# A change to a kernel

A Trainium2 kernel in raw Bass. Each change is traced through the code before it is run; then its result is given, and at the end why.

## The inputs

From the reference program:

~~~python
D_MODEL = 1024
BATCH = 1
SEQ = 128
DEPTH = 1
DEC_BATCH = 1
DEC_SEQ = 1024
PAST_LEN = 128
GRID_W = 64
D_FOURIER = 512
N_FOURIER_GROUPS = 8
FOURIER_GROUP = D_FOURIER // N_FOURIER_GROUPS
D_RWKV = D_MODEL - D_FOURIER
HEAD_SIZE = 64
N_RWKV_HEADS = D_RWKV // HEAD_SIZE
DECAY_LORA = 64
ICLR_LORA = 64
GATE_LORA = 128
D_RWKV_IN = 3 * D_RWKV + 2 * DECAY_LORA + 2 * ICLR_LORA + GATE_LORA
D_IN = D_FOURIER + D_RWKV_IN
D_FF = 2816
N_MOD = 9
RMS_EPS = 1e-6
GN_EPS = 64e-5
kernel_name = 'hybrid_fnet_rwkv7_diffusion_step'
_drawn_inputs = setup_inputs
def setup_inputs(seed: int = 0) -> dict:
    key = jax.random.key(seed)
    ks = jax.random.split(key, 32)
    f32 = jnp.float32
    def nrm(k, shape, s):
        return jax.random.normal(k, shape, f32) * s
    def unif(k, shape, lo, hi):
        return jax.random.uniform(k, shape, f32, lo, hi)
    L = DEPTH
    st_shape = (DEC_BATCH, DEPTH, N_RWKV_HEADS, HEAD_SIZE, HEAD_SIZE)
    return {
        'x_prompt': nrm(ks[0], (BATCH, SEQ, D_MODEL), 1.0),
        'x_sample': nrm(ks[1], (DEC_BATCH, DEC_SEQ, D_MODEL), 1.0),
        'state_fwd': nrm(ks[2], st_shape, 0.5),
        'state_bwd': nrm(ks[3], st_shape, 0.5),
        'c': nrm(ks[4], (DEC_BATCH, D_MODEL), 1.0),
        'c_ctx': nrm(ks[5], (D_MODEL,), 1.0),
        'w_mod': nrm(ks[6], (L, D_MODEL, N_MOD * D_MODEL), 0.5 * D_MODEL ** -0.5),
        'b_mod': nrm(ks[7], (L, N_MOD * D_MODEL), 0.02),
        'norm_g': 1.0 + nrm(ks[8], (L, 3, D_MODEL), 0.05),
        'ffn_w_gate': nrm(ks[9], (L, 2, D_MODEL, D_FF), D_MODEL ** -0.5),
        'ffn_w_up': nrm(ks[10], (L, 2, D_MODEL, D_FF), D_MODEL ** -0.5),
        'ffn_w_down': nrm(ks[11], (L, 2, D_FF, D_MODEL), D_FF ** -0.5),
        'w_in': nrm(ks[12], (L, D_MODEL, D_IN), D_MODEL ** -0.5),
        'shift_mu': unif(ks[13], (L, D_RWKV_IN), 0.2, 0.8),
        'decay_w0': unif(ks[14], (L, 2, D_RWKV), -6.0, -1.0),
        'decay_w2': nrm(ks[15], (L, 2, DECAY_LORA, D_RWKV), 0.5 * DECAY_LORA ** -0.5),
        'iclr_a0': nrm(ks[16], (L, 2, D_RWKV), 0.1),
        'iclr_a2': nrm(ks[17], (L, 2, ICLR_LORA, D_RWKV), 0.5 * ICLR_LORA ** -0.5),
        'gate_g2': nrm(ks[18], (L, GATE_LORA, D_RWKV), GATE_LORA ** -0.5),
        'k_k': 0.85 + nrm(ks[19], (L, D_RWKV), 0.05),
        'k_a': 1.0 + nrm(ks[20], (L, D_RWKV), 0.05),
        'r_k': nrm(ks[21], (L, D_RWKV), 0.1),
        'ln_x_w': 1.0 + nrm(ks[22], (L, D_RWKV), 0.05),
        'ln_x_b': nrm(ks[23], (L, D_RWKV), 0.02),
        'w_out': nrm(ks[24], (L, D_MODEL, D_MODEL), D_MODEL ** -0.5),
        'final_norm': 1.0 + nrm(ks[25], (D_MODEL,), 0.05),
    }
def setup_inputs(seed=0):
    import zlib
    import numpy as np
    out = dict(_drawn_inputs(seed))
    spreads = {}
    factors = {'state_fwd': 8.0, 'state_bwd': 8.0, 'ln_x_w': 8.0, 'ln_x_b': 34.479}
    for name, (base, spread) in spreads.items():
        noise = np.random.default_rng([zlib.crc32(name.encode()), seed]).standard_normal(out[name].shape)
        drawn = base * np.exp(spread * noise) if base else spread * noise
        out[name] = jnp.asarray(drawn.astype(out[name].dtype))
    for name, factor in factors.items():
        out[name] = (out[name] * factor).astype(out[name].dtype)
    return out
~~~

## The kernel

This version passes the check below. Parts that the changes do not touch are left out, as marked.

~~~python
from contextlib import ExitStack
from itertools import count
import numpy as np
import concourse.bass as bass
from concourse import mybir
ALU = mybir.AluOpType
ACT = mybir.ActivationFunctionType
F32 = mybir.dt.float32
F32R = mybir.dt.float32r
BF16 = mybir.dt.bfloat16
P = 128
D = 1024
KD = D // P
TS = 1024
TP = 128
T = TS + TP
NT = T // P
NC = 3
CW = T // NC
# ... lines 20 to 22 left out
GROUPS = FF // P // 2
# ... lines 24 to 31 left out
RMS_EPS = 1e-6
# ... lines 33 to 38 left out
C_ID, C_MASK, C_ONE, C_BLK, C_CLS = 0, 128, 384, 512, 640
# ... lines 40 to 61 left out
class Steps:
    def __init__(self, sem, names):
        self.sem, self.names, self.n = sem, list(names), 0
        self.count = {name: i + 1 for i, name in enumerate(self.names)}
        assert len(self.count) == len(self.names)
    def did(self, name, ins):
        assert self.names[self.n] == name, (self.names[self.n], name)
        self.n += 1
        ins.then_inc(self.sem, 1)
    def wait(self, eng, name):
        eng.wait_ge(self.sem, self.count[name])
class Stage:
    def __init__(self, nc):
        self.nc, self.sems, self.ctx = nc, [], ExitStack()
    def sem(self, name):
        s = self.ctx.enter_context(self.nc.semaphore(name))
        self.sems.append(s)
        return s
# ... lines 80 to 99 left out
        lo, hi = max(a, c * CW), min(b, (c + 1) * CW)
# ... lines 101 to 109 left out
        pe_t = Steps(pe_s, ["prm", "bias"] + [f"x{n}" for n in range(2 * NT)])
        dve_t = Steps(dve_s, ["prm", "bias"] + [f"x{n}" for n in range(0, 2 * NT, 2)])
        act_t = Steps(act_s, [f"x{n}" for n in range(1, 2 * NT, 2)])
        rows = [(io["c"], "c"), (io["c_ctx"].rearrange("(a n) -> a n", a=1), "c_ctx"),
                (io["norm_g"].rearrange("l i n -> (l i) n"), "norm_g"),
                (io["final_norm"].rearrange("(a n) -> a n", a=1), "final_norm"), (io["shift_mu"], "shift_mu"),
                (io["decay_w0"].rearrange("l i n -> (l i) n"), "w0"), (io["iclr_a0"].rearrange("l i n -> (l i) n"), "a0"),
                (io["k_k"], "k_k"), (io["k_a"], "k_a"), (io["r_k"], "r_k"), (io["ln_x_w"], "ln_w"), (io["ln_x_b"], "ln_b")]
# ... lines 118 to 167 left out
def mod_stage(nc, io, sb):
    SLOTS = 3
    with Stage(nc) as st, nc.psum_tensor("md_ps", [P, 4, 512], F32) as ps, \
# ... lines 171 to 173 left out
        c_zero, c_ready, summed, copied = st.sem("c_zero"), st.sem("c_ready"), st.sem("summed"), st.sem("copied")
        turned, quad_copied, own, done = st.sem("turned"), st.sem("quad_copied"), st.sem("own"), st.sem("done")
        wsrc = io["w_mod"].rearrange("l (k p) n -> p (l k) n", p=P)
        with st.block() as block:
# ... lines 178 to 190 left out
            def _(act):
                act.wait_ge(c_zero, 1)
                for s, name in enumerate(("c", "c_ctx")):
                    at, n = PRM[name]
# ... lines 195 to 215 left out
            def _(dve):
# ... lines 217 to 241 left out
                at, n = PRM["norm_g"]
                steps.did("sc", dve.tensor_scalar(mv[:, :, 1, :], mv[:, :, 1, :], 1.0, None, ALU.add))
                steps.wait(dve, "sc")
                for i in range(3):
                    m = mod[:, (3 * i + 1) * KD:(3 * i + 2) * KD, :]
                    last = dve.tensor_tensor(m, m, sb["prm"][:, at + i * KD:at + (i + 1) * KD].unsqueeze(2)
                                             .to_broadcast([P, KD, 2]), ALU.mult)
                steps.did("g", last)
# ... lines 250 to 269 stand in the diff
            return self.sb["prm"][:, at:at + 1]
        return self.sb["mod"][:, (3 * self.i + 1) * KD + k, s:s + 1]
    def shift(self, k, s):
# ... lines 273 to 339 stand in the diff
                                                                     rstd, ALU.mult, ALU.mult))
                continue
# ... lines 342 to 355 stand in the diff
    x = sb["x"]
    with Stage(nc) as st, nc.psum_tensor(f"ff_ps{f}", [P, 8, 512], F32) as ps, \
            nc.sbuf_tensor(f"ff_raw{f}", [P, RAW, D], F32) as raw, nc.sbuf_tensor(f"ff_whi{f}", [P, UNITS, D], F32R) as w_hi, \
            nc.sbuf_tensor(f"ff_wlo{f}", [P, UNITS, D], F32R) as w_lo, \
            nc.sbuf_tensor(f"ff_s{f}", [P, 4, CW], F32) as buf, nc.sbuf_tensor(f"ff_n{f}", [P, 2, T], F32) as tmp, \
            nc.sbuf_tensor(f"ff_uhi{f}", [P, 2, T], F32R) as hid_hi, nc.sbuf_tensor(f"ff_ulo{f}", [P, 2, T], F32R) as hid_lo, \
# ... lines 362 to 368 stand in the diff
        gate_free, up_free, down_free = st.sem("gate_free"), st.sem("up_free"), st.sem("down_free")
        hid_hi_s, hid_lo_s = st.sem("hid_hi_s"), st.sem("hid_lo_s")
        TILES, DOWNS = 2 * NC, NC * KD
        def unit_src(g, u):
            if u in (D0, D1):
                return io["ffn_w_down"][0, f, bass.ds((g * 2 + (u - D0)) * P, P), :]
# ... lines 375 to 379 left out
        with st.block() as block:
            @block.sync
            def _(sp):
                for u in range(RAW):
                    sp.dma_start(unit_dst(raw, u, u), unit_src(0, u)).then_inc(raw_in[u], 16)
                def rest(g):
                    for u in range(RAW, UNITS):
                        sp.wait_ge(w_lo_s, g * UNITS + (u - RAW + 1))
                        sp.dma_start(unit_dst(raw, u, u % RAW), unit_src(g, u)).then_inc(raw_in[u % RAW], 16)
                with sp.Fori(0, GROUPS - 1) as g:
                    rest(g)
                    for u in range(RAW):
                        sp.wait_ge(w_lo_s, g * UNITS + (u + RAW + 1))
                        sp.dma_start(unit_dst(raw, u, u), unit_src(g + 1, u)).then_inc(raw_in[u], 16)
# ... lines 394 to 404 stand in the diff
                            if c == 0:
                                pe.wait_ge(w_lo_s, g * UNITS + (u + 1))
                            pe.wait_ge(free, g * TILES + (t + 1))
                            for k in range(KD):
                                ks = slice(k * P, (k + 1) * P)
                                last = mm3(pe, ps[:, base + t % 2, 0:CW], w_hi[:, u, ks], w_lo[:, u, ks],
                                           h_hi[:, k, cols], h_lo[:, k, cols], k == 0, k == KD - 1)
                            last.then_inc(done, 1)
                    for n in range(DOWNS):
                        c, o = n // KD, n % KD
                        if n == 0:
                            pe.wait_ge(w_lo_s, g * UNITS + UNITS)
                        if o == 0:
                            pe.wait_ge(hid_lo_s, g * TILES + (NC + c + 1))
                        pe.wait_ge(down_free, g * DOWNS + (n + 1))
                        for m in range(2):
                            os = slice(o * P, (o + 1) * P)
                            cols = slice(c * CW, (c + 1) * CW)
# ... lines 423 to 432 stand in the diff
                def split(g, u):
                    act.wait_ge(raw_in[u % RAW], (g * 2 + (u // RAW + 1)) * 16)
                    act.activation(w_hi[:, u, :], raw[:, u % RAW, :], ACT.Copy).then_inc(w_hi_s, 1)
                def hidden(g, t):
                    act.wait_ge(gate_done, g * TILES + (t + 1))
                    act.wait_ge(up_free, g * TILES + (t + 1))
                    act.activation(silu[:, t % 2, :], ps[:, t % 2, 0:CW], ACT.Silu).then_inc(gate_free, 1)
                    m, c = t // NC, t % NC
                    act.wait_ge(up_free, g * TILES + (t + 3))
# ... lines 442 to 466 stand in the diff
            @block.vector
            def _(dve):
                dve.sem_inc(up_free, 2)
                def split(g, u):
                    dve.wait_ge(w_hi_s, g * UNITS + (u + 1))
                    dve.tensor_tensor(w_lo[:, u, :], raw[:, u % RAW, :], w_hi[:, u, :].bitcast(F32), ALU.subtract)\
                       .then_inc(w_lo_s, 1)
                def hidden(g, t):
                    m, c = t // NC, t % NC
                    dve.wait_ge(gate_free, g * TILES + (t + 3))
                    dve.wait_ge(up_done, g * TILES + (t + 1))
                    dve.tensor_tensor(hid[:, t % 2, :], ps[:, 2 + t % 2, 0:CW], silu[:, t % 2, :], ALU.mult)\
                       .then_inc(up_free, 1)
                    dve.wait_ge(hid_hi_s, g * TILES + (t + 1))
                    dve.tensor_tensor(hid_lo[:, m, c * CW:(c + 1) * CW], hid[:, t % 2, :],
                                      hid_hi[:, m, c * CW:(c + 1) * CW].bitcast(F32), ALU.subtract).then_inc(hid_lo_s, 1)
                def update(g, n):
                    c, o = n // KD, n % KD
                    dve.wait_ge(down_done, g * DOWNS + (n + 1))
                    for s, a, b in parts(c):
                        xs = x[:, o, c * CW + a:c * CW + b]
                        last = dve.scalar_tensor_tensor(xs, ps[:, 4 + n % 4, a:b],
                                                        sb["mod"][:, (3 * (2 * f) + 2) * KD + o, s:s + 1], xs,
# ... lines 490 to 516 stand in the diff
def project_stage(nc, io, sb, h_hi, h_lo, zd, u):
    RAW = 2
    with Stage(nc) as st, nc.psum_tensor("pj_ps", [P, 8, 512], F32) as ps, \
            nc.sbuf_tensor("pj_raw", [P, RAW, D], F32) as raw, nc.sbuf_tensor("pj_whi", [P, 2, D], F32R) as w_hi, \
# ... lines 521 to 527 stand in the diff
        z_copied, shifted, own, mu_s, z_free = st.sem("z_copied"), st.sem("shifted"), st.sem("own"), st.sem("mu_s"), st.sem("z_free")
        wsrc = io["w_in"][0].rearrange("(k p) n -> p k n", p=P)
        NU = NP
        PAIRS, LAST = NZ // 2, NZ - 1
        ADDS = 6
        TILES = NZ + NU
# ... lines 534 to 537 left out
        with st.block() as block:
            @block.sync
            def _(sp):
# ... lines 541 to 554 left out
                for n in range(2 * AHEAD, NZ):
                    store(n, n % 2)
                    if n + 4 < TILES:
                        sp.wait_ge(w_lo_s, n + 3)
                        load(sp, n + 4, n % 2)
                sp.wait_ge(z_out[0], 16 * (PAIRS + 1))
# ... lines 561 to 580 stand in the diff
                    tile(n, n % 2)
            @block.scalar
            def _(act):
                act.sem_inc(chunk_free, 2 * NC)
                def z_tile(i, b):
                    act.wait_ge(z_free, i + 1)
                    for c in range(NC):
                        act.wait_ge(chunk_done, i * NC + (c + 1))
                        act.activation(z[:, b, c * CW:(c + 1) * CW], ps[:, 4 * b + c, 0:CW], ACT.Copy).then_inc(chunk_free, 1)
# ... lines 590 to 601 stand in the diff
                        upper(i * 2 + b + 2, b, (i + 2) * 16)
                for n in range(2 * PAIRS, TILES):
# ... lines 604 to 613 left out
            def _(dve):
                dve.sem_inc(z_free, 2)
                at, _n = PRM["shift_mu"]
# ... lines 617 to 625 left out
                def lower(i, b):
                    dve.wait_ge(w_hi_s, i + 1)
                    dve.tensor_tensor(w_lo[:, b, :], raw[:, b, :], w_hi[:, b, :].bitcast(F32), ALU.subtract).then_inc(w_lo_s, 1)
                def z_tile(i, b, stored):
# ... lines 630 to 641 left out
                    for n, (dst, src, j) in enumerate(adds):
                        dve.wait_ge(own, i * ADDS + (n + 1))
                        ins = dve.scalar_tensor_tensor(dst, src, m[:, j:j + 1], dst, ALU.mult, ALU.add)
                        if n < ADDS - 1:
                            ins.then_inc(own, 1)
                        else:
# ... lines 648 to 659 stand in the diff
                with dve.Fori(1, PAIRS) as i:
                    for b in range(2):
                        z_tile(i * 2 + b, b, i * 16)
                        lower(i * 2 + (b + 2), b)
                z_tile(LAST, LAST % 2, 16 * PAIRS)
                for n in range(2 * PAIRS + 2, TILES):
                    lower(n, n % 2)
def fourier_stage(nc, io, sb, u, md):
    H = TS // 2
    HT = H // P
    with Stage(nc) as st, nc.psum_tensor("fo_ps", [P, 8, 512], F32) as ps, \
            nc.sbuf_tensor("fo_f", [P, 2, 256], F32) as feat, nc.sbuf_tensor("fo_eo", [P, 2, NP, H], F32) as eo, \
            nc.sbuf_tensor("fo_t", [P, HT, 2, NP, P], F32) as f, nc.sbuf_tensor("fo_fp", [P, NP, 256], F32) as fp, \
# ... lines 673 to 679 left out
        pe_t = Steps(st.sem("pe_s"), ["p0", "p1", "h"] + TOK + ["prompt", "mid"] + [f"{n}{j}" for j in range(NP) for n in "SC"])
        dve_t = Steps(st.sem("dve_s"), ["zero", "first", "e", "o"] + [n for n in TOK if n[0] == "e"] + ["mid"] +
                      [f"{n}{j}" for j in range(NP) for n in ("plus", "minus")])
        act_t = Steps(st.sem("act_s"), ["p0", "p1", "h"] + [n for n in TOK if n[0] == "o"] + ["prompt"] +
                      [f"S{j}" for j in range(NP)])
        with st.block() as block:
# ... lines 686 to 698 left out
            def _(pe):
# ... lines 700 to 708 left out
                for n, name in enumerate(TOK):
                    a, t = n // HT, n % HT
                    bank = (3 + n) % 8
# ... lines 712 to 748 left out
                dve_t.did("first", dve.tensor_copy(eo[:, 0, :, 0:1], u[:, :, 0:1]))
# ... lines 750 to 796 left out
        act_t = Steps(st.sem("act_s"), [f"m{k}" for k in range(KD)] + [f"w{o}" for o in range(KD)])
        dve_t = Steps(st.sem("dve_s"), [f"m{k}" for k in range(KD)] + ["w0", "w1"] +
                      [n for o in range(KD) for n in [f"x{o}_{c}" for c in range(NC)] + [f"w{o + 2}"] * (o + 2 < KD)])
        pe_t = Steps(st.sem("pe_s"), [f"o{o}_{c}" for o in range(KD) for c in range(NC)])
# ... lines 801 to 845 left out
                def lower(o):
                    act_t.wait(dve, f"w{o}")
                    dve_t.did(f"w{o}", dve.tensor_tensor(w_lo[:, o % 2, :], raw[:, o % 2, :],
                                                         w_hi[:, o % 2, :].bitcast(F32), ALU.subtract))
# ... lines 850 to 862 left out
    def __init__(self, nc, ctx):
        def sbuf(name, shape, dt=F32):
            return ctx.enter_context(nc.sbuf_tensor("rw_" + name, shape, dt))
        self.lora = sbuf("lora", [P, 3, T])
        self.reset = sbuf("reset", [P, T], BF16)
        self.w2, self.a2, self.g2 = sbuf("w2", [P, P]), sbuf("a2", [P, P]), sbuf("g2", [P, P])
        self.pp = sbuf("pp", [P, 10])
        self.pn = sbuf("pn", [P, 10])
        self.kk = sbuf("kk", [P, T])
        self.sq = sbuf("sq", [P, T])
        self.bonus = sbuf("bonus", [P, T])
        self.inv = sbuf("inv", [P, 2 * NT])
        self.rkv = sbuf("rkv", [P, 3, T])
        self.ar = sbuf("ar", [P, 2, 2, T])
        self.bk = sbuf("bk", [P, 2, NCH, 2, HS])
        self.gr = sbuf("gr", [P, 2, 2, NCH, 2 * HS])
        self.bt = sbuf("bt", [P, 2, NCH, P])
        self.sv = sbuf("sv", [P, 2, 2, NCH, HS])
        wt = sbuf("wt", [P, 2, 2, NCH, HS])
        self.wt = wt[0:HS]
        self.work = sbuf("work", [P, 6144])
        self.pc = sbuf("pc", [P, 2, NCH])
        self.m = sbuf("m", [P, 2, 2, HS])
        self.mp = sbuf("mp", [P, 2, HS])
        self.m0 = sbuf("m0", [P, 2, HS])
        self.st = sbuf("st", [P, 2, HS])
        w = wt[:, :, :, :, :].rearrange("p d h c n -> p (d h c n)")
        g = self.gr[:, :, :, :, :].rearrange("p d h c n -> p (d h c n)")
        self.sw, self.ai = [[w[:, n * T:(n + 1) * T] for n in (m, m + 1)] for m in (0, 2)]
        self.e1, self.e2 = [[g[:, n * T:(n + 1) * T] for n in (m, m + 1)] for m in (0, 2)]
# ... lines 893 to 898 left out
        last = pe.matmul(ps[:, 2 * t:2 * t + 2], x[:, t * P:(t + 1) * P], sb["cst"][:, C_BLK:C_BLK + P:HS],
                         start=True, stop=True)
# ... lines 901 to 903 left out
        last = pe.matmul(ps[:, t * P:(t + 1) * P], wide[:, (c * NC + t) * P:(c * NC + t + 1) * P],
                         sb["cst"][:, C_ID:C_ID + P], start=True, stop=True)
# ... lines 906 to 928 left out
    def __init__(self, st, io, sb, rw, zd, p, ps):
        self.io, self.sb, self.rw, self.zd, self.p, self.ps = io, sb, rw, zd, p, ps
        self.z_in, self.w_in = [st.sem(f"z_in{n}") for n in range(3)], [st.sem(f"w_in{n}") for n in range(2)]
        self.pe_t = Steps(st.sem("prep_pe"), self.ITEMS)
        self.act_t = Steps(st.sem("prep_act"), ["kraw", "sq"] + [x for i in range(NCH) for x in self.act_names(i)])
        self.dve_t = Steps(st.sem("prep_dve"), ["pn", "ka1"] + [x for i in range(NCH) for x in self.dve_names(i)])
# ... lines 935 to 944 left out
        return (self.act_t if name[0] in "wa" else self.dve_t)
# ... lines 946 to 948 left out
        rw, cols = self.rw, bass.ds(self.p * P, P)
# ... lines 950 to 952 left out
        for dst, name, sem in ((rw.w2, "decay_w2", self.w_in[0]), (rw.a2, "iclr_a2", self.w_in[1])):
            sp.dma_start(dst[:, :], self.io[name][0].rearrange("d i n -> (d i) n")[:, cols]).then_inc(sem, 16)
    def pe(self, pe, i):
        rw = self.rw
        for name in self.items(i):
            n = self.ITEMS.index(name)
            if n >= 2:
                before = self.ITEMS[n - 2]
                self.of(before).wait(pe, before)
            bank = self.ps[:, n % 2, :]
            if name == "ss":
                self.act_t.wait(pe, "sq")
                last = head_sums(pe, self.sb, bank, rw.sq[:, :])
            else:
                c = int(name[-1])
                if name[0] in "wa":
                    d, which = int(name[1]), "wa".index(name[0])
                    rows = slice(HS * d, HS * d + HS)
                    pe.wait_ge(self.w_in[which], 16)
                    last = pe.matmul(bank[:, 0:CW], (rw.w2, rw.a2)[which][rows, :], rw.lora[rows, which, c * CW:(c + 1) * CW],
                                     start=True, stop=True)
                else:
                    self.dve_t.wait(pe, "wide")
                    last = spread(pe, self.sb, bank, rw.sq[:, :], c)
            self.pe_t.did(name, last)
# ... lines 978 to 1066 left out
        act_t = Steps(st.sem("act_s"), ["P0", "iP0", "P1", "iP1", "Pp0", "Pp1"])
        dve_t = Steps(st.sem("dve_s"), ["pp"] + [f"{n}{d}" for d in range(2) for n in ("pc", "R", "Lp", "B", "K")] +
                      ["A0", "A1", "bonus"])
# ... lines 1070 to 1118 left out
        pe_t = Steps(st.sem("pe_s"), [x for n in range(2 * NG) for x in ([f"g{n}", f"b{n}"] + [f"v{n}"] * (n < NG))] + ["m0"])
        dve_t = Steps(st.sem("dve_s"), [f"g{n}" for n in range(2 * NG)] + ["m0"])
        act_t = Steps(st.sem("act_s"), [x for n in range(2 * NG) for x in ([f"b{n}"] + [f"v{n}"] * (n < NG))])
# ... lines 1122 to 1194 left out
        tmp = work[0:2 * U, 0:2048].rearrange("p (b i j) -> p b i j", b=2, i=B)
# ... lines 1196 to 1282 left out
        at = rw.bk[0:HS, :, :, :, :].rearrange("p d c b n -> p d c (b n)")
        NB = 2 * U // 8
        pe_t = Steps(st.sem("pe_s"), ["f0", "f1", "w0", "w1"] + [f"z{n}" for n in range(NB)] + [f"u{n}" for n in range(NB)] +
                     [f"a{n}" for n in range(6)])
        dve_t = Steps(st.sem("dve_s"), ["f0", "w0"] + [f"z{n}" for n in range(0, NB, 2)] + [f"u{n}" for n in range(0, NB, 2)] +
                      [f"a{n}" for n in range(0, 6, 2)])
        act_t = Steps(st.sem("act_s"), ["f1", "w1"] + [f"z{n}" for n in range(1, NB, 2)] + [f"u{n}" for n in range(1, NB, 2)] +
                      [f"a{n}" for n in range(1, 6, 2)])
        both = lambda n: dve_t if n % 2 == 0 else act_t
        first = lambda d: slice(0, B) if d == 0 else slice(B, HS)
# ... lines 1293 to 1382 left out
        pe_t = Steps(st.sem("pe_s"), [x for i in range(NCH) for x in (f"S{i}_0", f"S{i}_1", f"M{i}_0", f"Y{i}_0", f"M{i}_1", f"Y{i}_1")] +
                     ["st0", "st1"])
        dve_t = Steps(st.sem("dve_s"), ["zero"] + [x for i in range(NCH) for x in
                                                   [f"S{i}_0", f"S{i}_1"] + [f"M{i}_0", f"M{i}_1"]])
        act_t = Steps(st.sem("act_s"), [f"Y{i}_{d}" for i, d in SD] + ["st0", "st1"])
# ... lines 1388 to 1491 left out
def rw_finish(nc, sb, rw, md, p):
    y, yb, wide, c2 = (rw.work[:, n * T:(n + 1) * T] for n in range(4))
    b3 = lambda t: t.rearrange("p (c n) -> p c n", c=NC)
    pp = lambda n: rw.pp[:, PP[n]:PP[n] + 1]
    inv = rw.mp[:, 0, 0:2 * NT]
    with Stage(nc) as st, nc.psum_tensor(fresh("p_ps"), [P, 8, 512], F32) as ps:
        lo, hi = ps[:, 0:3, 0:CW], ps[:, 3:6, 0:CW]
        pe_t = Steps(st.sem("pe_s"), ["mean", "gate", "var", "rstd"])
# ... lines 1500 to 1565 left out
def mixer(nc, io, sb, zd, md):
    with nc.sbuf_tensor("mx_u", [P, NP, T], F32) as u:
        with nc.sbuf_tensor("h1_hi", [P, KD, T], F32R) as h_hi, nc.sbuf_tensor("h1_lo", [P, KD, T], F32R) as h_lo:
            project_stage(nc, io, sb, h_hi, h_lo, zd, u)
        fourier_stage(nc, io, sb, u, md)
# ... lines 1571 to 1610 stand in the diff
                    sp.wait_ge(copied[0], t + 1)
                    sp.wait_ge(copied[1], t + 1)
                    dst = io["y_sample"][0, t * P:(t + 1) * P, :] if t * P < TS else io["y_prompt"][0, :, :]
                    sp.dma_start(dst, rows[:, t % 4, :]).then_inc(stored[t % 4], 16)
                for n in range(4):
                    sp.wait_ge(stored[n], 16 * len(range(n, NT, 4)))
def program(nc, io, upto=99):
    with ExitStack() as ctx:
        def keep(name, shape, dt=F32):
            return ctx.enter_context(nc.sbuf_tensor(name, shape, dt))
# ... lines 1621 to 1625 left out
        with nc.sbuf_tensor("x", [P, KD, T], F32) as x:
# ... lines 1627 to 1629 left out
            with nc.sbuf_tensor("h0_hi", [P, KD, T], F32R) as h_hi, nc.sbuf_tensor("h0_lo", [P, KD, T], F32R) as h_lo:
# ... lines 1631 to 1634 left out
        with nc.sbuf_tensor("x_again", [P, KD, T], F32) as x:
# ... lines 1636 to 1638 left out
            if upto >= 3:
                with nc.sbuf_tensor("h2_hi", [P, KD, T], F32R) as h_hi, nc.sbuf_tensor("h2_lo", [P, KD, T], F32R) as h_lo:
# ... lines 1641 to 1659 left out
~~~

## The check

Each version is built for the chip and then run in the instruction-level simulator with its race detector on. The run must end, and the outputs must be finite and agree with the reference within bounds. A version can fail by a data race, a semaphore race, a deadlock, NaN or inf, wrong values, a read of memory that it has not written, or a refusal by the build. The simulator fills memory that was never written with NaN and refuses most reads of bytes that still belong to an earlier tile. The race detector takes semaphore waits and drains, with what follows from them, as order. Queue order serves between TensorE's matmuls and transposes, except in the row-tile case below; on another engine it does not order a compute instruction's write after an earlier compute instruction's read, whatever the distance. It also counts as data races, when nothing orders them, two engines on one PSUM bank and 32-partition quadrant, reads included; two matmuls from different row tiles of one tiling mode into one bank and quadrant; and two Pool instructions in which different Q7 cores both read or both write the same 16 partitions, the cores being counted from each operand's start partition. A wait on an engine's compute instruction covers its earlier compute instructions. Most reads of SBUF or PSUM bytes last written under another tensor's name are refused, padding included.

## Change 1, to the kernel above

~~~diff
--- before.py
+++ after.py
@@ -250,20 +250,34 @@
                 steps.did("h0", dve.tensor_scalar(mv[:, 0, 2, :], mv[:, 0, 2, :], 0.5, None, ALU.mult))
                 steps.did("h2", dve.tensor_scalar(mv[:, 2, 2, :], mv[:, 2, 2, :], 0.5, None, ALU.mult))
 class Norm:
-    def __init__(self, st, sb, i, h_hi, h_lo, tmp, inv, ps, banks):
-        self.sb, self.i, self.h_hi, self.h_lo, self.tmp, self.inv, self.ps, self.banks = \
-            sb, i, h_hi, h_lo, tmp, inv, ps, banks
-        ck = [(c, k) for c in range(NC) for k in range(KD)]
+    def __init__(self, st, sb, i, h_hi, h_lo, tmp, inv, ps, stats, banks):
+        self.sb, self.i, self.h_hi, self.h_lo, self.inv, self.ps, self.stats, self.banks = \
+            sb, i, h_hi, h_lo, inv, ps, stats, banks
+        self.sq, self.nrm, self.acc = tmp
         self.final = h_lo is None
-        self.pe_t = Steps(st.sem("norm_pe"), ["sum"] + [f"wide{c}" for c in range(NC)])
-        self.act_t = Steps(st.sem("norm_act"), [f"sq{k}" for k in range(KD)] + ["sqrt"] +
-                           [f"hi{c}_{k}" for c, k in ck if not self.final])
-        names = []
-        for c in range(NC):
-            names += [x for k in range(KD) for x in ([f"n{c}_{k}"] + ([f"lo{c}_{k - 1}"] if k else []))]
-            names += [f"lo{c}_{KD - 1}"]
-        self.dve_t = Steps(st.sem("norm_dve"), [f"acc{k}" for k in range(1, KD)] + ["ms", "inv", "wide"] +
-                           [n for n in names if n[0] == "n" or not self.final])
+        self.pe_t = Steps(st.sem("norm_pe"), [f"{n}{c}" for c in range(NC) for n in ("sum", "wide")])
+        self.act_t = Steps(st.sem("norm_act"), [
+            *self.names("sq", 0, 0, KD), *self.names("sq", 1, 0, KD // 2), "sqrt0", *self.names("sq", 1, KD // 2, KD),
+            *self.hi(0, 0, 3), "sqrt1", *self.hi(0, 3, KD),
+            *[x for k in range(4) for x in (*self.names("sq", 2, 2 * k, 2 * k + 2), *self.hi(1, k, k + 1))],
+            *self.hi(1, 4, 6), "sqrt2", *self.hi(1, 6, KD), *self.hi(2, 0, KD)])
+        self.dve_t = Steps(st.sem("norm_dve"), [
+            *self.names("acc", 0, 1, KD), *self.names("acc", 1, 1, KD // 2), "ms0", *self.names("acc", 1, KD // 2, KD),
+            "inv0", "wide0", *self.chunk(0, 0, 2), "ms1", *self.chunk(0, 2, 4), "inv1", *self.chunk(0, 4, 5), "wide1",
+            *self.chunk(0, 5, KD + 1),
+            *[x for k in range(4) for x in (*self.names("acc", 2, max(1, 2 * k), 2 * k + 2), *self.chunk(1, k, k + 1))],
+            *self.chunk(1, 4, 6), "ms2", *self.chunk(1, 6, 7), "inv2", *self.chunk(1, 7, 8), "wide2",
+            *self.chunk(1, 8, KD + 1), *self.chunk(2, 0, KD + 1)])
+    @staticmethod
+    def names(name, c, first, last):
+        return [f"{name}{c}_{k}" for k in range(first, last)]
+    def hi(self, c, first, last):
+        return [] if self.final else self.names("hi", c, first, last)
+    def chunk(self, c, first, last):
+        out = []
+        for k in range(first, last):
+            out += [f"n{c}_{k}"] * (k < KD) + [f"lo{c}_{k - 1}"] * (k > 0 and not self.final)
+        return out
     def scale(self, k, s):
         if self.final:
             at = PRM["final_norm"][0] + k
@@ -273,67 +287,105 @@
         return self.sb["mod"][:, 3 * self.i * KD + k, s:s + 1]
     def ready(self, eng, c):
         self.dve_t.wait(eng, f"n{c}_{KD - 1}" if self.final else f"lo{c}_{KD - 1}")
-    def temp(self, c, k):
+    def temp(self, t, c, k):
         n = (c * KD + k) % 3
-        return self.tmp[1][:, n * CW:(n + 1) * CW]
-    def bank(self, c):
-        return self.banks[(c + 1) % len(self.banks)]
-    def pe(self, pe):
-        self.dve_t.wait(pe, f"acc{KD - 1}")
-        for t in range(NT):
-            last = pe.matmul(self.ps[:, self.banks[0], t:t + 1], self.tmp[2][:, t * P:(t + 1) * P],
-                             self.sb["cst"][:, C_ONE:C_ONE + 1], start=True, stop=True)
-        self.pe_t.did("sum", last)
-        self.dve_t.wait(pe, "wide")
-        for c in range(NC):
-            if c >= len(self.banks):
-                self.dve_t.wait(pe, f"n{c - len(self.banks)}_{KD - 1}")
+        return t[:, n * CW:(n + 1) * CW]
+    def pe(self, pe, c):
+        for c in ((0, 1), (2, ), ())[c]:
+            self.dve_t.wait(pe, f"acc{c}_{KD - 1}")
+            for t in range(NC):
+                last = pe.matmul(self.ps[:, self.stats, c * NC + t:c * NC + t + 1],
+                                 self.acc[:, (c * NC + t) * P:(c * NC + t + 1) * P],
+                                 self.sb["cst"][:, C_ONE:C_ONE + 1], start=True, stop=True)
+            self.pe_t.did(f"sum{c}", last)
+            self.dve_t.wait(pe, f"wide{c}")
             for t in range(NC):
                 at = (c * NC + t) * P
-                last = pe.matmul(self.ps[:, self.bank(c), t * P:(t + 1) * P], self.tmp[0][:, at:at + P],
+                last = pe.matmul(self.ps[:, self.banks[c], t * P:(t + 1) * P], self.acc[:, at:at + P],
                                  self.sb["cst"][:, C_ID:C_ID + P], start=True, stop=True)
             self.pe_t.did(f"wide{c}", last)
-    def act_squares(self, act):
-        for k in range(KD):
-            if k >= 2:
-                self.dve_t.wait(act, f"acc{max(k - 2, 1)}")
-            self.act_t.did(f"sq{k}", act.activation(self.tmp[k % 2], self.sb["x"][:, k, :], ACT.Square))
-    def act_sqrt(self, act):
-        self.dve_t.wait(act, "ms")
-        self.act_t.did("sqrt", act.activation(self.inv[:, :], self.inv[:, :], ACT.Sqrt))
+    def act_squares(self, act, c, first, last):
+        for k in range(first, last):
+            if c or k >= 3:
+                n, kk = divmod(c * KD + k - 3, KD)
+                self.dve_t.wait(act, f"acc{n}_{max(kk, 1)}")
+            self.act_t.did(f"sq{c}_{k}", act.activation(self.temp(self.sq, c, k), self.sb["x"][:, k, c * CW:(c + 1) * CW],
+                                                        ACT.Square))
+    def act_sqrt(self, act, c):
+        self.dve_t.wait(act, f"ms{c}")
+        inv = self.inv[:, c * NC:(c + 1) * NC]
+        self.act_t.did(f"sqrt{c}", act.activation(inv, inv, ACT.Sqrt))
+    def act_head(self, act):
+        self.act_squares(act, 0, 0, KD)
+        self.act_squares(act, 1, 0, KD // 2)
+        self.act_sqrt(act, 0)
+        self.act_squares(act, 1, KD // 2, KD)
     def act_chunk(self, act, c):
         for k in range(KD):
+            if c == 0 and k == 3:
+                self.act_sqrt(act, 1)
+            if c == 1 and k < 4:
+                self.act_squares(act, 2, 2 * k, 2 * k + 2)
+            if c == 1 and k == 6:
+                self.act_sqrt(act, 2)
+            if self.final:
+                continue
             self.dve_t.wait(act, f"n{c}_{k}")
             for s, a, b in parts(c):
-                last = act.activation(self.h_hi[:, k, c * CW + a:c * CW + b], self.temp(c, k)[:, a:b],
+                last = act.activation(self.h_hi[:, k, c * CW + a:c * CW + b], self.temp(self.nrm, c, k)[:, a:b],
                                       ACT.Identity, bias=self.shift(k, s))
             self.act_t.did(f"hi{c}_{k}", last)
-    def dve_sums(self, dve):
-        for k in range(1, KD):
-            self.act_t.wait(dve, f"sq{k}")
+    def dve_sums(self, dve, c, first, last):
+        acc = self.acc[:, c * CW:(c + 1) * CW]
+        for k in range(max(first, 1), last):
+            self.act_t.wait(dve, f"sq{c}_{k}")
             if k > 1:
-                self.dve_t.wait(dve, f"acc{k - 1}")
-            self.dve_t.did(f"acc{k}", dve.tensor_tensor(self.tmp[2], self.tmp[0] if k == 1 else self.tmp[2],
-                                                        self.tmp[k % 2], ALU.add))
-        self.pe_t.wait(dve, "sum")
-        self.dve_t.did("ms", dve.tensor_scalar(self.inv[:, :], self.ps[:, self.banks[0], 0:NT], RMS_EPS, None, ALU.add))
-    def dve_wide(self, dve):
-        self.act_t.wait(dve, "sqrt")
-        self.dve_t.did("inv", dve.reciprocal(self.inv[:, :], self.inv[:, :]))
-        self.dve_t.wait(dve, "inv")
-        self.dve_t.did("wide", dve.tensor_copy(self.tmp[0].rearrange("p (t n) -> p t n", t=NT),
-                                               self.inv[:, :].unsqueeze(2).to_broadcast([P, NT, P])))
+                self.dve_t.wait(dve, f"acc{c}_{k - 1}")
+            self.dve_t.did(f"acc{c}_{k}", dve.tensor_tensor(acc, self.temp(self.sq, c, 0) if k == 1 else acc,
+                                                            self.temp(self.sq, c, k), ALU.add))
+    def dve_mean(self, dve, c):
+        self.pe_t.wait(dve, f"sum{c}")
+        cols = slice(c * NC, (c + 1) * NC)
+        self.dve_t.did(f"ms{c}", dve.tensor_scalar(self.inv[:, cols], self.ps[:, self.stats, cols], RMS_EPS, None, ALU.add))
+    def dve_inverse(self, dve, c):
+        self.act_t.wait(dve, f"sqrt{c}")
+        inv = self.inv[:, c * NC:(c + 1) * NC]
+        self.dve_t.did(f"inv{c}", dve.reciprocal(inv, inv))
+    def dve_widen(self, dve, c):
+        self.dve_t.wait(dve, f"inv{c}")
+        self.dve_t.did(f"wide{c}", dve.tensor_copy(
+            self.acc[:, c * CW:(c + 1) * CW].rearrange("p (t n) -> p t n", t=NC),
+            self.inv[:, c * NC:(c + 1) * NC].unsqueeze(2).to_broadcast([P, NC, P])))
+    def dve_head(self, dve):
+        self.dve_sums(dve, 0, 1, KD)
+        self.dve_sums(dve, 1, 1, KD // 2)
+        self.dve_mean(dve, 0)
+        self.dve_sums(dve, 1, KD // 2, KD)
+        self.dve_inverse(dve, 0)
+        self.dve_widen(dve, 0)
     def dve_chunk(self, dve, c):
         def lower(k):
             self.act_t.wait(dve, f"hi{c}_{k}")
             for s, a, b in parts(c):
                 cols = slice(c * CW + a, c * CW + b)
-                last = dve.scalar_tensor_tensor(self.h_lo[:, k, cols], self.temp(c, k)[:, a:b],
+                last = dve.scalar_tensor_tensor(self.h_lo[:, k, cols], self.temp(self.nrm, c, k)[:, a:b],
                                                 self.shift(k, s), self.h_hi[:, k, cols].bitcast(F32), ALU.add, ALU.subtract)
             self.dve_t.did(f"lo{c}_{k}", last)
-        self.pe_t.wait(dve, f"wide{c}")
-        rstd, x = self.ps[:, self.bank(c), 0:CW], self.sb["x"]
-        for k in range(KD):
+        rstd, x = self.ps[:, self.banks[c], 0:CW], self.sb["x"]
+        extra = {(0, 2): (self.dve_mean, 1), (0, 4): (self.dve_inverse, 1), (0, 5): (self.dve_widen, 1),
+                 (1, 6): (self.dve_mean, 2), (1, 7): (self.dve_inverse, 2), (1, 8): (self.dve_widen, 2)}
+        for k in range(KD + 1):
+            if (c, k) in extra:
+                what, n = extra[c, k]
+                what(dve, n)
+            if c == 1 and k < 4:
+                self.dve_sums(dve, 2, 2 * k, 2 * k + 2)
+            if k == KD:
+                if not self.final:
+                    lower(KD - 1)
+                continue
+            if k == 0:
+                self.pe_t.wait(dve, f"wide{c}")
             if self.final:
                 cols = slice(c * CW, (c + 1) * CW)
                 self.dve_t.did(f"n{c}_{k}", dve.scalar_tensor_tensor(self.h_hi[:, k, cols], x[:, k, cols], self.scale(k, 0),
@@ -342,14 +394,11 @@
             if c * KD + k >= 3:
                 self.dve_t.wait(dve, "lo{}_{}".format(*divmod(c * KD + k - 3, KD)))
             for s, a, b in parts(c):
-                last = dve.scalar_tensor_tensor(self.temp(c, k)[:, a:b],
-                                                x[:, k, c * CW + a:c * CW + b], self.scale(k, s), rstd[:, a:b],
-                                                ALU.mult, ALU.mult)
+                last = dve.scalar_tensor_tensor(self.temp(self.nrm, c, k)[:, a:b], x[:, k, c * CW + a:c * CW + b],
+                                                self.scale(k, s), rstd[:, a:b], ALU.mult, ALU.mult)
             self.dve_t.did(f"n{c}_{k}", last)
             if k:
                 lower(k - 1)
-        if not self.final:
-            lower(KD - 1)
 def ffn_stage(nc, io, sb, f, h_hi, h_lo):
     UNITS, RAW = 6, 3
     G0, U0, G1, U1, D0, D1 = range(UNITS)
@@ -362,7 +411,8 @@
             nc.sbuf_tensor(f"ff_inv{f}", [P, NT], F32) as inv:
         silu, hid = buf[:, 0:2, :], buf[:, 2:4, :]
         norm = Norm(st, sb, 2 * f, h_hi, h_lo,
-                    [tmp[:, 0, :], buf[:, :, :].rearrange("p n c -> p (n c)")[:, 0:T], tmp[:, 1, :]], inv, ps, (4, 5, 6, 7))
+                    [tmp[:, 0, :], buf[:, :, :].rearrange("p n c -> p (n c)")[:, 0:T], tmp[:, 1, :]], inv, ps, 4,
+                    (5, 6, 7))
         raw_in = [st.sem(f"raw_in{n}") for n in range(RAW)]
         w_hi_s, w_lo_s = st.sem("w_hi_s"), st.sem("w_lo_s")
         gate_done, up_done, down_done = st.sem("gate_done"), st.sem("up_done"), st.sem("down_done")
@@ -394,11 +444,12 @@
                 rest(GROUPS - 1)
             @block.tensor
             def _(pe):
-                def group(g):
+                def group(g, first):
                     for t in range(TILES):
                         m, c = t // NC, t % NC
                         cols = slice(c * CW, (c + 1) * CW)
-                        if m == 0:
+                        if first and m == 0:
+                            norm.pe(pe, c)
                             norm.ready(pe, c)
                         for which, base, free, done in ((G0, 0, gate_free, gate_done), (U0, 2, up_free, up_done)):
                             u = which + 2 * m
@@ -423,10 +474,9 @@
                             last = mm3(pe, ps[:, 4 + n % 4, 0:CW], w_hi[:, D0 + m, os], w_lo[:, D0 + m, os],
                                        hid_hi[:, m, cols], hid_lo[:, m, cols], m == 0, m == 1)
                         last.then_inc(down_done, 1)
-                norm.pe(pe)
-                with pe.Fori(0, GROUPS - 1) as g:
-                    group(g)
-                group(GROUPS - 1)
+                group(0, True)
+                with pe.Fori(1, GROUPS) as g:
+                    group(g, False)
             @block.scalar
             def _(act):
                 act.sem_inc(gate_free, 2)
@@ -442,25 +492,27 @@
                     act.wait_ge(down_free, g * DOWNS + 4)
                     act.activation(hid_hi[:, m, c * CW:(c + 1) * CW], hid[:, t % 2, :], ACT.Copy).then_inc(hid_hi_s, 1)
                 def group(g, last):
-                    for m in range(2):
-                        for c in range(NC):
-                            hidden(g, m * NC + c)
-                        if not last:
-                            act.wait_ge(up_done, g * TILES + NC * (m + 1))
-                            split(g + 1, G0 + 2 * m)
-                            split(g + 1, U0 + 2 * m)
+                    for t in range(TILES):
+                        hidden(g, t)
+                        if t == NC - 1:
+                            act.wait_ge(up_done, g * TILES + NC)
+                            split(g, D0)
+                            split(g, D1)
+                        if t == NC + 1 and not last:
+                            split(g + 1, G0)
+                            split(g + 1, U0)
                     if not last:
-                        act.wait_ge(down_done, g * DOWNS + DOWNS)
-                        split(g + 1, D0)
-                        split(g + 1, D1)
-                norm.act_squares(act)
+                        act.wait_ge(up_done, g * TILES + TILES)
+                        split(g + 1, G1)
+                        split(g + 1, U1)
+                norm.act_head(act)
                 split(0, G0)
-                norm.act_sqrt(act)
+                norm.act_chunk(act, 0)
                 split(0, U0)
-                for c in range(NC):
-                    norm.act_chunk(act, c)
-                for u in range(2, UNITS):
-                    split(0, u)
+                norm.act_chunk(act, 1)
+                split(0, G1)
+                norm.act_chunk(act, 2)
+                split(0, U1)
                 with act.Fori(0, GROUPS - 1) as g:
                     group(g, False)
                 group(GROUPS - 1, True)
@@ -490,27 +542,28 @@
                                                         ALU.mult, ALU.add)
                     last.then_inc(down_free, 1)
                 def group(g, last):
-                    for m in range(2):
-                        for c in range(NC):
-                            hidden(g, m * NC + c)
-                        if not last:
-                            split(g + 1, G0 + 2 * m)
-                            split(g + 1, U0 + 2 * m)
+                    for t in range(TILES):
+                        hidden(g, t)
+                        if t == NC - 1:
+                            split(g, D0)
+                            split(g, D1)
+                        if t == NC + 1 and not last:
+                            split(g + 1, G0)
+                            split(g + 1, U0)
                     for n in range(DOWNS):
                         update(g, n)
-                    if not last:
-                        split(g + 1, D0)
-                        split(g + 1, D1)
-                norm.dve_sums(dve)
+                        if n in (7, 15) and not last:
+                            split(g + 1, G1 if n == 7 else U1)
+                norm.dve_head(dve)
                 split(0, G0)
-                norm.dve_wide(dve)
+                norm.dve_chunk(dve, 0)
                 split(0, U0)
-                for c in range(NC):
-                    norm.dve_chunk(dve, c)
+                norm.dve_chunk(dve, 1)
+                split(0, G1)
+                norm.dve_chunk(dve, 2)
+                split(0, U1)
                 norm.ready(dve, NC - 1)
                 dve.sem_inc(down_free, 4)
-                for u in range(2, UNITS):
-                    split(0, u)
                 with dve.Fori(0, GROUPS - 1) as g:
                     group(g, False)
                 group(GROUPS - 1, True)
@@ -521,7 +574,7 @@
             nc.sbuf_tensor("pj_wlo", [P, 2, D], F32R) as w_lo, nc.sbuf_tensor("pj_z", [P, 2, T], F32) as z, \
             nc.sbuf_tensor("pj_zo", [P, 2, T], F32) as zo, nc.sbuf_tensor("pj_mu", [P, NZ, 7], F32) as mu, \
             nc.sbuf_tensor("pj_n", [P, 3, T], F32) as tmp, nc.sbuf_tensor("pj_inv", [P, NT], F32) as inv:
-        norm = Norm(st, sb, 1, h_hi, h_lo, [tmp[:, n, :] for n in range(3)], inv, ps, (3, 7))
+        norm = Norm(st, sb, 1, h_hi, h_lo, [tmp[:, n, :] for n in range(3)], inv, ps, 6, (7, 3, 5))
         raw_in = [st.sem(f"raw_in{n}") for n in range(RAW)]
         z_out = [st.sem(f"z_out{n}") for n in range(2)]
         w_hi_s, w_lo_s, chunk_done, chunk_free = st.sem("w_hi_s"), st.sem("w_lo_s"), st.sem("chunk_done"), st.sem("chunk_free")
@@ -561,20 +614,23 @@
                 sp.wait_ge(z_out[1], 16 * PAIRS)
             @block.tensor
             def _(pe):
-                def tile(i, b):
-                    pe.wait_ge(w_lo_s, i + 1)
+                def tile(i, b, first=False):
                     for c in range(NC):
                         cols = slice(c * CW, (c + 1) * CW)
-                        if b == 0:
+                        if first:
+                            norm.pe(pe, c)
                             norm.ready(pe, c)
+                        if c == 0:
+                            pe.wait_ge(w_lo_s, i + 1)
                         pe.wait_ge(chunk_free, i * NC + (c + 1))
                         for k in range(KD):
                             ks = slice(k * P, (k + 1) * P)
                             last = mm3(pe, ps[:, 4 * b + c, 0:CW], w_hi[:, b, ks], w_lo[:, b, ks],
                                        h_hi[:, k, cols], h_lo[:, k, cols], k == 0, k == KD - 1)
                         last.then_inc(chunk_done, 1)
-                norm.pe(pe)
-                with pe.Fori(0, PAIRS) as i:
+                tile(0, 0, True)
+                tile(1, 1)
+                with pe.Fori(1, PAIRS) as i:
                     for b in range(2):
                         tile(i * 2 + b, b)
                 for n in range(2 * PAIRS, TILES):
@@ -590,12 +646,12 @@
                 def upper(i, b, count):
                     act.wait_ge(raw_in[b], count)
                     act.activation(w_hi[:, b, :], raw[:, b, :], ACT.Copy).then_inc(w_hi_s, 1)
-                norm.act_squares(act)
+                norm.act_head(act)
                 upper(0, 0, 16)
-                norm.act_sqrt(act)
+                norm.act_chunk(act, 0)
                 upper(1, 1, 16)
-                for c in range(NC):
-                    norm.act_chunk(act, c)
+                norm.act_chunk(act, 1)
+                norm.act_chunk(act, 2)
                 with act.Fori(0, PAIRS) as i:
                     for b in range(2):
                         z_tile(i * 2 + b, b)
@@ -648,12 +704,12 @@
                             ins.then_inc(shifted, 1)
                     dve.wait_ge(shifted, i + 1)
                     dve.sem_inc(z_free, 1)
-                norm.dve_sums(dve)
+                norm.dve_head(dve)
                 lower(0, 0)
-                norm.dve_wide(dve)
+                norm.dve_chunk(dve, 0)
                 lower(1, 1)
-                for c in range(NC):
-                    norm.dve_chunk(dve, c)
+                norm.dve_chunk(dve, 1)
+                norm.dve_chunk(dve, 2)
                 for b in range(2):
                     z_tile(b, b, None)
                     lower(b + 2, b)
@@ -1571,40 +1627,41 @@
 def out_stage(nc, io, sb, y):
     with Stage(nc) as st, nc.psum_tensor("ou_ps", [P, 8, 512], F32) as ps, nc.sbuf_tensor("ou_y", [P, 4, D], F32) as rows, \
             nc.sbuf_tensor("ou_n", [P, 3, T], F32) as tmp, nc.sbuf_tensor("ou_inv", [P, NT], F32) as inv:
-        norm = Norm(st, sb, 3, y, None, [tmp[:, n, :] for n in range(3)], inv, ps, (6, 7))
+        norm = Norm(st, sb, 3, y, None, [tmp[:, n, :] for n in range(3)], inv, ps, 4, (5, 6, 7))
         turned, stored = st.sem("turned"), [st.sem(f"stored{n}") for n in range(4)]
         copied = {0: st.sem("copied_dve"), 1: st.sem("copied_act")}
         with st.block() as block:
             @block.tensor
             def _(pe):
-                norm.pe(pe)
                 for n in range(2 * NT):
                     t, half = n // 2, n % 2
-                    norm.ready(pe, t // NC)
-                    if n >= 6:
-                        pe.wait_ge(copied[n % 2], (n - 6) // 2 + 1)
+                    if n % (2 * NC) == 0:
+                        norm.pe(pe, t // NC)
+                        norm.ready(pe, t // NC)
+                    if n >= 4:
+                        pe.wait_ge(copied[n % 2], (n - 4) // 2 + 1)
                     for k in range(4):
-                        last = pe.transpose(ps[:, n % 6, k * P:(k + 1) * P], y[:, half * 4 + k, t * P:(t + 1) * P],
+                        last = pe.transpose(ps[:, n % 4, k * P:(k + 1) * P], y[:, half * 4 + k, t * P:(t + 1) * P],
                                             sb["cst"][:, C_ID:C_ID + P])
                     last.then_inc(turned, 1)
-            def copy(eng, half, do):
-                for t in range(NT):
+            def copy(eng, half, c, do):
+                for t in range(c * NC, (c + 1) * NC):
                     eng.wait_ge(turned, 2 * t + half + 1)
                     if t >= 4:
                         eng.wait_ge(stored[t % 4], 16 * (t // 4))
-                    do(rows[:, t % 4, half * 512:(half + 1) * 512], ps[:, (2 * t + half) % 6, :]).then_inc(copied[half], 1)
+                    do(rows[:, t % 4, half * 512:(half + 1) * 512], ps[:, (2 * t + half) % 4, :]).then_inc(copied[half], 1)
             @block.vector
             def _(dve):
-                norm.dve_sums(dve)
-                norm.dve_wide(dve)
+                norm.dve_head(dve)
                 for c in range(NC):
                     norm.dve_chunk(dve, c)
-                copy(dve, 0, dve.tensor_copy)
+                    copy(dve, 0, c, dve.tensor_copy)
             @block.scalar
             def _(act):
-                norm.act_squares(act)
-                norm.act_sqrt(act)
-                copy(act, 1, lambda o, i: act.activation(o, i, ACT.Copy))
+                norm.act_head(act)
+                for c in range(NC):
+                    norm.act_chunk(act, c)
+                    copy(act, 1, c, lambda o, i: act.activation(o, i, ACT.Copy))
             @block.sync
             def _(sp):
                 for t in range(NT):
~~~

### Trace

1. Hunks in order.
- `Norm.__init__`: step lists rebuilt per 384-token chunk; buffers renamed `sq`, `nrm`, `acc`; one stats bank plus one bank per chunk.
- `Norm` methods: squares, sums, mean, sqrt, reciprocal and widening split by chunk; three-slot `temp` for `sq` and `nrm`; later chunks' work interleaved.
- `ffn_stage`: stats bank 4, wide banks 5, 6, 7; PE runs `norm.pe(pe, c)` inside group 0; D0/D1 are split at t=2, next G0/U0 at t=4, next G1/U1 after t=5 (DVE at n=7, 15).
- `project_stage`: stats bank 6, wide banks 7, 3, 5; tiles 0 and 1 peeled on PE; `w_lo_s` waited at c=0.
- `out_stage`: transposes rotate over 4 banks; stats 4, wide 5, 6, 7; copies interleaved by chunk.

2. Do the `Steps` lists match the calls? ACT emits sq0_0..7, sq1_0..3, sqrt0, sq1_4..7; chunk 0 then gives hi0_0..2, sqrt1, hi0_3..7. Chunk 1 gives pairs sq2_{2k}, sq2_{2k+1}, then hi1_k for k=0..3, hi1_4,5, sqrt2, hi1_6,7. DVE head: acc0_1..7, acc1_1..3, ms0, acc1_4..7, inv0, wide0. Chunk 0: n0, n1, lo0 | ms1 | n2, lo1, n3, lo2 | inv1 | n4, lo3 | wide1 | the rest, with lo7 from k=8. Chunk 1, k=0: `max(1, 0)` gives acc2_1 only, in list and code alike; wide2 precedes lo1_7 in both. PE: `((0, 1), (2, ), ())[c]` is evaluated before `c` is rebound, giving sum0, wide0, sum1, wide1, then sum2, wide2. With `final`, hi and lo vanish on both sides. All names match.

3. Is a `sq` slot rewritten too early? Index m = 8c+k, slot m%3, with a wait on the sum at m-3. Index 3 waits acc0_1, which reads squares 0 and 1. Index 8 (slot 2) waits acc0_5. Index 11 waits `acc1_{max(0,1)}` = acc1_1, the reader of index 8. Index 19 waits acc2_1, and index 23 waits acc2_4. Each covers the slot's only reader, and through it ACT's own old write.

4. `acc` doubles as the widened buffer. PE reads acc_c in `sum{c}`; DVE waits for it in `dve_mean`, well before `wide{c}` overwrites those columns, and the wide matmul waits `wide{c}`. Chunks occupy disjoint 384 columns. `inv` columns are 0:3, 3:6, 6:9, each passing ms, sqrt, inv, wide with a wait at every hop. The in-place `acc` sums wait for their predecessor. The product acc.T with the identity puts inv[p,t] at column p, as before.

5. Stats bank: could PE write sum1 while DVE reads ms0? PE waits `wide0` between them, and wide0 follows ms0 on DVE. The same holds for wide1 before sum2. Wide banks in the FFN are distinct, so wide1 into bank 6 does not meet DVE reads of bank 5. `start=True` clears written bits and not data (the Trainium skill, PSUM page), so earlier stat columns and wide blocks stay intact.

6. Norm plus FFN start: is there a cycle? PE at t=0 needs acc0, wide0, acc1, wide1. DVE reaches wide1 at chunk 0, k=5, needing sqrt1, which ACT does after hi0_2; n0_2 is already made by k=2. Then PE waits lo0_7, `w_lo_s` 1, and 2 for U0, which follows chunk 0 on both engines. Gate and up at t=0 use the initial credit of 2. At t=1 PE needs acc2_7 (DVE chunk 1, k=3), then wide2 (k=8). DVE's ms2 at k=6 needs sum2, which is behind only PE's tile t=0; that tile needed U0, already lowered. ACT sqrt2 follows hi1_5. At t=1 the second credit serves. At t=2 PE needs lo2_7 and gate_free 3, given by ACT hidden(0,0) after U1. ACT chunk 2 needs wide2, already issued. No cycle.

7. `nrm` is `buf` slots 0..2, and `silu` is slots 0 and 1. Formerly further splits lay between the norm and hidden(0,0), with U1's raw load now gated by G0 only. Does ACT write `silu[:, 0]` before lo2_5 has read slot 0 (index 21)? ACT waited n2_7 for hi2_7. DVE order is n2_6, lo2_5, n2_7, and the wait covers lo2_5, which itself waited hi2_5. Later slot 0 has no reader: indices 22 and 23 are slots 1 and 2. Slot 1 is written by hidden(0,1), after hidden(0,0) has waited `up_free` >= 3, an increment from DVE hidden(0,0), after all lows. Slot 2 is `hid` 0, written by DVE after `norm.ready(dve, NC - 1)`, i.e. lo2_7. The suspicion closes.

8. Banks 4..7 pass to the down products: `dve.sem_inc(down_free, 4)` follows the wait on lo2_7, so all DVE reads of stats and wide banks are finished.

9. Weight slots. Split order is G0, U0, G1, U1, D0, D1, then the next G0: still unit order, so the `w_lo_s`, `w_hi_s` and raw counts hold. Group g, D0/D1: ACT waits `up_done` >= 6g+3. That increment comes after PE's down products of g-1 in TensorE order; matmuls complete in program order (the Trainium skill, TensorE page). G0/U0 of g+1 at t=4: last readers were t=0..2, covered by the same wait. G1/U1: `up_done` >= 6g+6 covers t=3..5. DVE's `w_lo` writes wait `w_hi_s` from ACT behind those waits.

10. Raw loads, g=0: u=3 waits 1, u=4 waits 2, u=5 waits 3. For the next group u=0 waits 4, u=1 waits 5, u=2 waits 6. G1 of g+1 needs D1 lowered, done at t=2. U1 of g+1 (u=3) waits 6(g+1)+1, i.e. G0 lowered at t=4. DVE's split at n=7 needs ACT past hidden(g,5), which nothing later blocks. ACT hidden(g+1,0) waits down_free 24(g+1)+4 only after its own splits. Middle group 5: D1 completes at count 36, and PE's n=0 wait is 36. Last group 10: D0, D1 are still split at t=2 and loaded by `rest(GROUPS - 1)`, with no g+1 work. PE covers 0 and 1..10.

11. Project: tile 0 uses banks 0, 1, 2 against norm banks 6, 7, 3, 5. Tile 1 uses 4, 5, 6; may it write 5 while DVE reads rstd of chunk 2? PE waited lo2_7 at tile 0, c=2. Its `w_lo_s` wait at c=0 precedes every weight read. DVE chunk 0 needs lower(0,0) and upper(0,0), neither with a wait of its own on PE. PE's `sum2` follows tile 0 c=0, which needs lo0_7, w_lo 1 and initial credits. The tiles number the same: 0, 1, then 2i+b from i=1. The lines loading the first raw slots are left out but unchanged.

12. Output: n=4 rewrites bank 0 and waits `copied[0]` >= 1, the copy of n=0; n=5 waits `copied[1]` >= 1; n=17 waits 7, the copy of n=13. DVE reads even banks, ACT odd, stats and wide are 4..7. Cycle test: transposes 4 and 5 need copies from after chunk 0, which need only sum1 and wide1, issued before n=0. At n=6 PE waits acc2_7; ACT's sq2 comes after copying t=0..2, whose transposes end at n=5. Wide2 then precedes n=6. `stored` waits begin at t=4, fed by SP from t=0. It closes.

13. No fault is found. The riskiest new access is ACT's first `silu[:, 0]` write over `nrm` slot 0, closed by `self.dve_t.wait(act, f"n{c}_{k}")` at n2_7, behind lo2_5. Next is the overwrite of `w_hi[:, D0]`, closed by `act.wait_ge(up_done, g * TILES + NC)`. The forecast is a pass.

Verdict before the run: it passes the check (chance of passing: 91 in 100).

### Result

The version passed the check.

## Why change 1 passed

A near version deadlocked:

~~~text
DeadlockException: Deadlock detected!
simulate(): machine quiescent with 57 timeline(s) still parked — deadlock:
  core 0 I-11547: parked on SemWait { wait: SyncWait { sync_type: semaphore, id: 117, ant_name: Some("copied_dve"), wait_mode: sem_ge_imm, wait_value: Some(1), wait_reg: None }, receive_overhead_ns: 29 }
  core 0 I-11717: parked on SemWait { wait: SyncWait { sync_type: semaphore, id: 100, ant_name: Some("norm_pe"), wait_mode: sem_ge_imm, wait_value: Some(5), wait_reg: None }, receive_overhead_ns: 7 }
~~~

From that version to this one:

~~~diff
--- before.py
+++ after.py
@@ -1656,7 +1656,5 @@
                 for c in range(NC):
                     norm.dve_chunk(dve, c)
-                    if c:
-                        copy(dve, 0, c - 1, dve.tensor_copy)
-                copy(dve, 0, NC - 1, dve.tensor_copy)
+                    copy(dve, 0, c, dve.tensor_copy)
             @block.scalar
             def _(act):
@@ -1664,7 +1662,5 @@
                 for c in range(NC):
                     norm.act_chunk(act, c)
-                    if c:
-                        copy(act, 1, c - 1, lambda o, i: act.activation(o, i, ACT.Copy))
-                copy(act, 1, NC - 1, lambda o, i: act.activation(o, i, ACT.Copy))
+                    copy(act, 1, c, lambda o, i: act.activation(o, i, ACT.Copy))
             @block.sync
             def _(sp):
~~~

The output stage could most easily have broken. PE issues `sum2` only at n=6, behind transposes n=4 and n=5, which reuse banks 0 and 1. Transpose n=4 waits `copied[0]` >= (4-4)//2+1 = 1. DVE waits for `sum2` inside chunk 1, at k=6, through the `extra` entry `(1, 6): (self.dve_mean, 2)`. The first copies must therefore precede that wait. `copy(dve, 0, c, dve.tensor_copy)` directly after `norm.dve_chunk(dve, c)` ensures it: chunk 0 needs only steps up to `wide1`, all issued by PE before n=0.

The near version put the copy of chunk 0 after `norm.dve_chunk(dve, 1)`. Its message shows one instruction parked on `copied_dve` >= 1 and one on `norm_pe` >= 5. The PE steps are `sum0`, `wide0`, `sum1`, `wide1`, `sum2`, so 5 is `sum2`. The message names no engines. In the code only DVE's `dve_mean(2)` waits for `sum2`, while `copied_dve` >= 1 is awaited by PE at n=4 and also by SP at t=0, through `sp.wait_ge(copied[0], t + 1)`. PE at n=4 and DVE in `dve_mean(2)` wait for each other; SP is only a bystander.

The deciding rule, from the code: an engine's stream stops at an unmet wait, so nothing another engine needs first may stand behind it. The same cycle of semaphore waits would hang a chip (not run). The simulator pass settles nothing about the chip.

The trace in hindsight. The forecast was right. Step 12 decided it: copies of chunk 0 need "only sum1 and wide1, issued before n=0", and n=6 is reached only after copies free banks 0 and 1. That is the link the near version cut. Recounted: n=17 waits (17-4)//2+1 = 7, the ACT copy of t=6, which is n=13. Step 13 ranked the `silu` overwrite and the `D0` overwrite as riskiest and did not rank the copy order, though step 12 had closed it. Step 11 relied in part on left-out raw-load lines and said so. The pass settles, for the simulator, the `silu` reuse and the norm and FFN wait order.

To carry over. When per-chunk work is interleaved and a bank rotation shrinks, trace for each engine whether the consumer's copies that free a bank come before that consumer's own wait on a producer step issued behind the blocked reuse.
